# A change to a kernel

A Trainium2 kernel in raw Bass. Each change is traced through the code before it is run; then its result is given, and at the end why.

## The inputs

From the reference program:

~~~python
D_MODEL = 1024
BATCH = 1
SEQ = 256
DEPTH = 1
HEAD_DIM = 64
MIX_WIDTH = D_MODEL
A_WIDTH = D_MODEL // 4
A_HEADS = A_WIDTH // HEAD_DIM
A_DK = HEAD_DIM
A_DV = HEAD_DIM
B_WIDTH = D_MODEL // 2
B_BLOCKS = B_WIDTH // HEAD_DIM
B_CONV = 4
LRU_C = 8.0
C_WIDTH = MIX_WIDTH - A_WIDTH - B_WIDTH
C_HEADS = C_WIDTH // HEAD_DIM
C_DV = HEAD_DIM
C_DK = C_DV // 2
C_GATE_RANK = 16
C_GATE_NORM = 16.0
CHUNK = 64
D_FF = 2688
FFN_CONV = 3
EPS = 1e-6
F_FLOOR = 1e-20
IN_SIZES = (A_HEADS * A_DK, A_HEADS * A_DK, A_HEADS * A_DV, A_HEADS * A_DV,
            B_WIDTH, B_WIDTH,
            C_HEADS * C_DK, C_HEADS * C_DK, C_WIDTH, C_WIDTH, C_GATE_RANK)
IN_SPLITS = tuple(int(s) for s in np.cumsum(IN_SIZES)[:-1])
IN_COLS = int(sum(IN_SIZES))
DEPTH_2 = 2
BLK = 128
GRID_W = 64
WIN_HEADS = 4
WIN_KV_HEADS = 2
WINDOW = 128
MLA_HEADS = 4
MLA_Q_RANK = 256
MLA_KV_RANK = 128
MLA_NOPE = 64
MLA_ROPE = 32
MLA_V = 64
AX_HEADS = 4
AX_KV_HEADS = 2
DIFF_HEADS = 4
DIFF_QK = 32
def setup_inputs(seed=0):
    out = dict(first_inputs(seed))
    for name, value in second_inputs(seed + 1).items():
        if name != "x":
            out[name + "_2"] = value
    return out
def setup_inputs(seed=0):
    import zlib
    import numpy as np
    out = dict(_drawn_inputs(seed))
    spreads = {}
    factors = {'hgrn_norm': 3.765,
     'rg_b_a': 8.0,
     'rg_b_x': 4.866,
     'gla_b_gate': 4.128,
     'gla_norm': 3.719,
     'win_sink_2': 8.0,
     'mla_q_norm_2': 8.0,
     'mla_kv_norm_2': 8.0,
     'ax_q_norm_2': 8.0,
     'ax_k_norm_2': 8.0,
     'diff_subln_2': 8.0}
    for name, (base, spread) in spreads.items():
        noise = np.random.default_rng([zlib.crc32(name.encode()), seed]).standard_normal(out[name].shape)
        drawn = base * np.exp(spread * noise) if base else spread * noise
        out[name] = jnp.asarray(drawn.astype(out[name].dtype))
    for name, factor in factors.items():
        out[name] = (out[name] * factor).astype(out[name].dtype)
    return out
~~~

## The kernel

This version passes the check below. Parts that the changes do not touch are left out, as marked.

~~~python
from contextlib import ExitStack
import numpy as np
import concourse.bass as bass
from concourse import mybir
from concourse.alu_op_type import AluOpType as ALU
F32 = mybir.dt.float32
BF16 = mybir.dt.bfloat16
I32 = mybir.dt.int32
F32R = mybir.dt.float32r
ACT = mybir.ActivationFunctionType
X = mybir.AxisListType.X
P = 128
S = 256
M = S // P
D = 1024
KD = D // P
HALF = 512
HD = 64
A_Q, A_F, A_I, A_G, B_X, B_G, C_Q, C_K, C_V, C_G, C_LR = 0, 256, 512, 768, 1024, 1536, 2048, 2176, 2304, 2560, 2816
IN1 = 2832
LR_RANK = 16
DFF1 = 2688
FT1 = DFF1 // P
EPS1 = 1e-6
F_FLOOR = 1e-20
LEVELS = [1, 2, 4, 8, 16, 32, 64, 128]
CHUNK = 64
BANK_HEADS = [[(0, 0, 64, 0), (2, 0, 64, 1), (4, 0, 32, 2)],
# ... lines 29 to 31 left out
BANK_SLOT = [0, 3, 6, 7]
LAYERS = 2
IN2 = 2208
WIN_Q, WIN_K, WIN_V = 0, 256, 384
MLA_Q, MLA_KV, MLA_KR = 512, 768, 896
AX_Q, AX_V = 928, 1312
DF_Q, DF_K, DF_V = 1440, 1696, 1952
NOPE, ROPE = 64, 32
# ... lines 40 to 42 left out
ALPHA = float((2 * LAYERS) ** 0.25)
WCOLS = 256
# ... lines 45 to 55 left out
    def angles(pos, dim):
        inv = (np.float32(10000.0) ** (-np.arange(0, dim, 2, dtype=np.float32) / np.float32(dim))).astype(np.float32)
        a = pos.astype(np.float32)[:, None] * inv[None, :]
        return np.cos(a).astype(np.float32), np.sin(a).astype(np.float32)
# ... lines 60 to 76 left out
CONSTS = {"ident": (P, P), "win_bias": (P, M, 4, S), "dif_bias": (P, M, 4, S), "rope": (P, M, 6, 16),
          "masks": (P, 7, P), "keep": (P, 2, 3, S), "lam_init": (LAYERS, 2)}
class Counter:
    def __init__(self, nc, ctx, name):
        self.sem, self.n = ctx.enter_context(nc.semaphore(name)), 0
    def tick(self, ins, by=1):
        ins.then_inc(self.sem, by)
        self.n += by
        return (self, self.n)
def program(nc, A, C, out):
    ctx = ExitStack()
    with ctx:
        def sb(name, shape, dt=F32):
            return ctx.enter_context(nc.sbuf_tensor(name, shape, dt))
        pe, act, dve, pool, sp = nc.tensor, nc.scalar, nc.vector, nc.gpsimd, nc.sync
        bank = [ctx.enter_context(nc.psum_tensor(f"bank{i}", [P, HALF], F32)) for i in range(8)]
        counters = []
        def counter(name):
            counters.append(Counter(nc, ctx, name))
            return counters[-1]
        c_pe, c_act, c_dve, c_pool = (counter(n) for n in ("pe_steps", "act_steps", "dve_steps", "pool_steps"))
        c_gu = [counter(f"gate_up_loaded{i}") for i in range(2)]
        c_dn = [counter(f"down_loaded{i}") for i in range(2)]
        c_gu_hi = [counter(f"gate_up_hi{i}") for i in range(2)]
        c_dn_hi = [counter(f"down_hi{i}") for i in range(2)]
        c_gu_lo = [counter(f"gate_up_split{i}") for i in range(2)]
        c_dn_lo = [counter(f"down_split{i}") for i in range(2)]
        c_gate, c_up, c_down, c_conv, c_gelu, c_prod, c_ahi, c_alo = (counter(n) for n in (
            "gate_done", "up_done", "down_done", "conv_done", "nonlin_done", "product_done", "product_hi", "product_split"))
        c_par = counter("parameters_loaded")
        c_gain = counter("gains_loaded")
        c_gain2, c_row2, c_ln2 = counter("layer_gains_loaded"), counter("layer_rows_loaded"), counter("layer_ln_loaded")
        c_ident = counter("identity_loaded")
        c_uq = counter("mla_weights_loaded")
        c_row = counter("rows_loaded")
        c_lng = counter("ln_rows_loaded")
        c_out = counter("output_stored")
        def need(eng, *marks):
            best = {}
            for c, v in marks:
                best[id(c)] = (c, max(v, best.get(id(c), (c, 0))[1]))
            for c, v in best.values():
                if v > 0:
                    eng.wait_ge(c.sem, v)
        def did(eng, ins):
            return {id(pe): c_pe, id(act): c_act, id(dve): c_dve, id(pool): c_pool}[id(eng)].tick(ins)
        in_flight = []
        def land():
            need(sp, *in_flight)
            in_flight.clear()
        def fresh_counters():
            nc.all_engine_barrier()
            for c in counters:
                if c not in (c_gain, c_row, c_lng):
                    sp.sem_clear(c.sem)
                    c.n = 0
            for c in (*c_gu_lo, *c_dn_lo):
                sp.sem_inc(c.sem, 1)
                c.n = 1
            nc.all_engine_barrier()
            ring_state.update(next=0, staged_free=[[], []], split_free=[[], []], dn_staged_free=[[], []], dn_split_free=[[], []])
            x_ok.clear()
        st_gu = [sb(f"st_gu{i}", [P, KD * WCOLS]) for i in range(2)]
        hi_gu = [sb(f"hi_gu{i}", [P, KD * WCOLS], F32R) for i in range(2)]
        lo_gu = [sb(f"lo_gu{i}", [P, KD * WCOLS], F32R) for i in range(2)]
        st_dn = [sb(f"st_dn{i}", [P, D]) for i in range(2)]
        hi_dn = [sb(f"hi_dn{i}", [P, D], F32R) for i in range(2)]
        lo_dn = [sb(f"lo_dn{i}", [P, D], F32R) for i in range(2)]
        x = sb("x", [P, M, D])
        n = sb("n", [P, M, D])
        xTh = sb("xTh", [P, KD, S], F32R)
        xTl = sb("xTl", [P, KD, S], F32R)
        proj = sb("proj", [P, M, IN2])
        act32 = sb("act32", [P, 2, S])
        actTh = sb("actTh", [P, 2, S], F32R)
        actTl = sb("actTl", [P, 2, S], F32R)
        nonlin = sb("nonlin", [P, 2, S])
        conv = sb("conv", [P, 2, S])
        ident = sb("ident", [P, P])
        zeros = sb("zeros", [P, HALF], BF16)
        rows = sb("rows", [P, P])
        rows2 = sb("rows2", [P, P])
        par1 = sb("par1", [P, 60])
        parc = sb("parc", [P, 4, FT1])
        lnT = sb("lnT", [P, 6, KD])
        gb = sb("gb", [P, 2, D])
        stats = sb("stats", [P, M, 2, 6])
        mv = sb("mv", [P, M, 2])
        ms = sb("ms", [P, M])
        sd = sb("sd", [P, M])
        rs = sb("rs", [P, M])
        nmr = sb("nmr", [P, M])
        gbo = sb("gbo", [P, M, D])
        big = sb("big", [P, 12900])
        class Carve:
            def __init__(self):
                self.at = 0
            def __call__(self, *shape):
                size = int(np.prod(shape))
                v = big[:, self.at:self.at + size]
                self.at += size
                assert self.at <= 12900, self.at
                if len(shape) == 2:
                    v = v.rearrange("p (a b) -> p a b", a=shape[0])
                if len(shape) == 3:
                    v = v.rearrange("p (a b c) -> p a b c", a=shape[0], b=shape[1])
                if len(shape) == 4:
                    v = v.rearrange("p (a b c d) -> p a b c d", a=shape[0], b=shape[1], c=shape[2])
                return v
        def bc(ap, axis, count):
            shape = list(ap.shape)
            shape.insert(axis, count)
            return ap.unsqueeze(axis).to_broadcast(shape)
        def all_partitions(ap1d, width):
            return ap1d.rearrange("(a n) -> a n", a=1).to_broadcast([P, width])
        ring_state = {"next": 0, "staged_free": [[], []], "split_free": [[], []], "dn_staged_free": [[], []], "dn_split_free": [[], []]}
        def mm3(o, lhs, rhs, start, stop, **kw):
            pe.matmul(o, lhs[0], rhs[0], start=start, stop=False, **kw)
            pe.matmul(o, lhs[0], rhs[1], start=False, stop=False, **kw)
            return pe.matmul(o, lhs[1], rhs[0], start=False, stop=stop, **kw)
        def prepare(dram, width=WCOLS, low_by=dve):
            i = ring_state["next"]
            ring_state["next"] = 1 - i
            need(sp, *ring_state["staged_free"][i])
            v = st_gu[i][:, :].rearrange("p (k n) -> p k n", k=KD)
            ld = c_gu[i].tick(sp.dma_start(v[:, :, 0:width], dram.rearrange("(k p) n -> p k n", p=P)), 16)
            hv = hi_gu[i][:, :].rearrange("p (k n) -> p k n", k=KD)
            lv = lo_gu[i][:, :].rearrange("p (k n) -> p k n", k=KD)
            need(act, ld, *ring_state["split_free"][i])
            h = c_gu_hi[i].tick(act.activation(hv[:, :, 0:width], v[:, :, 0:width], ACT.Copy))
            need(low_by, h)
            lo = c_gu_lo[i].tick(low_by.tensor_tensor(lv[:, :, 0:width], v[:, :, 0:width], hv[:, :, 0:width].bitcast(F32), ALU.subtract))
            ring_state["staged_free"][i] = [lo]
            return i, lo, width, hv, lv
# ... lines 211 to 231 left out
            def high(k):
                ps = temps[k % 4] if bias else bank[4 + k % 4][:, 0:S]
                need(act, full_ok[k])
                hi = xTh[:, k, :]
                hi_ok[k] = did(act, act.activation(hi, ps, ACT.Copy, scale=gain(k)) if gain and not bias else act.activation(hi, ps, ACT.Copy))
# ... lines 237 to 260 left out
            def add(m, h):
                xs = x[:, m, h * HALF:(h + 1) * HALF]
                if added:
                    need(dve, added[m], *x_ok)
                    xd[m, h] = did(dve, dve.scalar_tensor_tensor(out=xs, in0=xs, scalar=alpha, in1=bank[2 * m + h][:, :],
                                                                 op0=ALU.mult, op1=ALU.add))
            def statistics(m, h):
                need(dve, *([xd[m, h]] if added else []))
                bn[m, h] = did(dve, dve.bn_stats(stats[:, m, h, :], x[:, m, h * HALF:(h + 1) * HALF]))
# ... lines 270 to 282 left out
            def scales(m, k):
                one = slice(m, m + 1)
                need(dve, k)
                k = did(dve, dve.reciprocal(rs[:, one], sd[:, one]))
                if centred:
                    need(dve, k)
                    k = did(dve, dve.scalar_tensor_tensor(out=nmr[:, one], in0=mv[:, m, 0:1], scalar=-1.0, in1=rs[:, one], op0=ALU.mult, op1=ALU.mult))
                return k
# ... lines 291 to 324 left out
        def update_x(*ready):
            nonlocal x_ok
            need(pool, *ready)
            for m in range(M):
                k = did(pool, pool.tensor_tensor(x[:, m, :], n[:, m, :], gb[:, 0, :], ALU.mult))
                need(pool, k)
                k = did(pool, pool.tensor_tensor(x[:, m, :], x[:, m, :], gb[:, 1, :], ALU.add))
            x_ok = [k]
        def token_chunk(prepared, out_of, ready):
            slot, split, width, hv, lv = prepared
            need(pe, split, *ready)
            ts = []
            for m in range(M):
                ms_ = slice(m * P, (m + 1) * P)
                for k in range(KD):
                    i = mm3(out_of(m), (xTh[:, k, ms_], xTl[:, k, ms_]), (hv[:, k, 0:width], lv[:, k, 0:width]), k == 0, k == KD - 1)
                ts.append(did(pe, i))
            ring_state["split_free"][slot] = [ts[-1]]
            return ts
        def out_product(w_dram, ahead, ready):
            chunks = list(ahead)
            for c in range(D // WCOLS):
                ts = token_chunk(chunks[c], lambda m: bank[2 * m + c // 2][:, (c % 2) * WCOLS:(c % 2 + 1) * WCOLS], ready)
                if c + 2 < D // WCOLS:
                    chunks.append(prepare(w_dram[:, (c + 2) * WCOLS:(c + 3) * WCOLS]))
            return ts
        def gu_view(buf, i):
            return buf[i][:, :].rearrange("p (w k n) -> p w k n", w=2, k=KD)
        def ffn_loads(gate_w, up_w, down_w):
            ring_state["next"] = 0
            for t in range(2):
                need(sp, *ring_state["staged_free"][t])
                for w, dram in ((0, gate_w), (1, up_w)):
                    c_gu[t].tick(sp.dma_start(gu_view(st_gu, t)[:, w], dram(t).rearrange("(k p) n -> p k n", p=P)), 16)
            for t in range(2):
                need(sp, *ring_state["dn_staged_free"][t])
                c_dn[t].tick(sp.dma_start(st_dn[t][:, :], down_w(t)), 16)
        def first_high(t, gu):
            loaded, hi_c, staged, hi, free = (c_gu, c_gu_hi, st_gu, hi_gu, "split_free") if gu else (c_dn, c_dn_hi, st_dn, hi_dn, "dn_split_free")
            need(act, (loaded[t], loaded[t].n), *ring_state[free][t])
            hi_c[t].tick(act.activation(hi[t][:, :], staged[t][:, :], ACT.Copy))
        def first_low(eng, t, gu):
            hi_c, lo_c, staged, hi, lo = (c_gu_hi, c_gu_lo, st_gu, hi_gu, lo_gu) if gu else (c_dn_hi, c_dn_lo, st_dn, hi_dn, lo_dn)
            need(eng, (hi_c[t], hi_c[t].n))
            lo_c[t].tick(eng.tensor_tensor(lo[t][:, :], staged[t][:, :], hi[t][:, :].bitcast(F32), ALU.subtract))
        def ffn_ahead(*weights):
            ffn_loads(*weights)
            for t in range(2):
                first_high(t, True)
                first_low(pool, t, True)
            first_high(0, False)
        def ffn_ahead_rest():
            first_low(dve, 0, False)
            first_high(1, False)
            first_low(dve, 1, False)
        def ffn(gate_w, up_w, down_w, tiles, ready, convolved):
            base = {id(c): c.n for c in counters}
            turns = -(-tiles // 2)
            def at(c, count):
                return base[id(c)] + count
            need(pe, *ready)
            for b in range(4):
                pe.matmul(bank[b][:, :], zeros[:, 0:P], zeros[:, :], start=True, stop=False, skip_group_check=True)
            need(dve, *ready)
            need(act, *ready)
            def split_next(it, t, which):
                if which == "gu":
                    act.wait_ge(c_gu[t].sem, at(c_gu[t], it * 32 + 32))
                    act.wait_ge(c_up.sem, at(c_up, it * 2 + t + 1))
                    act.activation(hi_gu[t][:, :], st_gu[t][:, :], ACT.Copy).then_inc(c_gu_hi[t].sem, 1)
                    dve.wait_ge(c_gu_hi[t].sem, at(c_gu_hi[t], it + 1))
                    dve.tensor_tensor(lo_gu[t][:, :], st_gu[t][:, :], hi_gu[t][:, :].bitcast(F32), ALU.subtract).then_inc(c_gu_lo[t].sem, 1)
                else:
                    act.wait_ge(c_dn[t].sem, at(c_dn[t], it * 16 + 16))
                    act.wait_ge(c_down.sem, at(c_down, it * 2 + t + 1))
                    act.activation(hi_dn[t][:, :], st_dn[t][:, :], ACT.Copy).then_inc(c_dn_hi[t].sem, 1)
                    dve.wait_ge(c_dn_hi[t].sem, at(c_dn_hi[t], it + 1))
                    dve.tensor_tensor(lo_dn[t][:, :], st_dn[t][:, :], hi_dn[t][:, :].bitcast(F32), ALU.subtract).then_inc(c_dn_lo[t].sem, 1)
            summed = []
            def turn(it, here, ahead, last=False):
                for t in range(ahead):
                    sp.wait_ge(c_gu_lo[t].sem, at(c_gu_lo[t], it))
                    for w, dram in ((0, gate_w), (1, up_w)):
                        sp.dma_start(gu_view(st_gu, t)[:, w], dram(it * 2 + (2 + t)).rearrange("(k p) n -> p k n", p=P)).then_inc(c_gu[t].sem, 16)
                for t in range(ahead):
                    sp.wait_ge(c_dn_lo[t].sem, at(c_dn_lo[t], it))
                    sp.dma_start(st_dn[t][:, :], down_w(it * 2 + (2 + t))).then_inc(c_dn[t].sem, 16)
                for t in range(here):
                    g, u = bank[4 + t], bank[6 + t]
                    hv, lv = gu_view(hi_gu, t), gu_view(lo_gu, t)
                    pe.wait_ge(c_gu_lo[t].sem, at(c_gu_lo[t], it))
                    for w, b, c in ((0, g, c_gate), (1, u, c_up)):
                        for k in range(KD):
                            i = mm3(b[:, 0:S], (hv[:, w, k, :], lv[:, w, k, :]), (xTh[:, k, :], xTl[:, k, :]), k == 0, k == KD - 1)
                        i.then_inc(c.sem, 1)
                    act.wait_ge(c_gate.sem, at(c_gate, it * 2 + t + 1))
                    if convolved:
                        tap_at = (lambda tap: parc[:, tap, bass.ds(it * 2 + t, 1)])
                        act.activation(conv[:, t, :], g[:, 0:S], ACT.Identity, scale=tap_at(2), bias=tap_at(3)).then_inc(c_conv.sem, 1)
                        for tap in (1, 0):
                            lag = 2 - tap
                            cs = conv[:, t, lag:S]
# ... lines 427 to 441 left out
                    if t < ahead:
                        split_next(it, t, "gu")
                for t in range(here):
                    pe.wait_ge(c_alo.sem, at(c_alo, it * 2 + t + 1))
                    pe.wait_ge(c_dn_lo[t].sem, at(c_dn_lo[t], it))
                    for m in range(M):
                        for h in range(2):
                            hs = slice(h * HALF, (h + 1) * HALF)
                            ts = slice(m * P, (m + 1) * P)
                            i = mm3(bank[2 * m + h][:, :], (actTh[:, t, ts], actTl[:, t, ts]), (hi_dn[t][:, hs], lo_dn[t][:, hs]),
                                    False, last and t == here - 1, skip_group_check=True)
                        if last and t == here - 1:
                            summed.append(did(pe, i))
                    if not last:
                        i.then_inc(c_down.sem, 1)
                for t in range(ahead):
                    split_next(it, t, "dn")
            act.preload_act_table(ACT.Gelu_apprx_tanh if convolved else ACT.Silu)
            with nc.Fori(0, tiles // 2 - 1) as it:
                turn(it, 2, 2)
            turn(tiles // 2 - 1, 2, tiles % 2, tiles % 2 == 0)
            if tiles % 2:
                turn(tiles // 2, 1, 0, True)
            act.preload_act_table(ACT.Sqrt)
            for t in range(2):
                uses = (tiles + 1 - t) // 2 - 1
                for cs, per in ((c_gu, 32), (c_dn, 16), (c_gu_hi, 1), (c_dn_hi, 1), (c_gu_lo, 1), (c_dn_lo, 1)):
                    cs[t].n += per * uses
            for c, per in ((c_gate, 1), (c_up, 1), (c_gelu, 1), (c_prod, 1), (c_ahi, 1), (c_alo, 1), (c_conv, 3 if convolved else 0)):
                c.n += per * tiles
            c_down.n += tiles - (tiles % 2 or 2)
            t = summed[-1]
            ring_state.update(next=0, staged_free=[[(c_gu_lo[i], c_gu_lo[i].n)] for i in range(2)], split_free=[[t], [t]],
                              dn_staged_free=[[(c_dn_lo[i], c_dn_lo[i].n)] for i in range(2)], dn_split_free=[[t], [t]])
            return summed
        def layer_vectors(l):
            for name, width in (("mla_q_norm_2", 256), ("mla_kv_norm_2", 128), ("ax_q_norm_2", 64), ("ax_k_norm_2", 64),
                                ("diff_subln_2", 64), ("win_sink_2", 4)):
                c_gain2.tick(sp.dma_start(gv[name], all_partitions(A[name][l], width)), 16)
            c_gain2.tick(sp.dma_start(gv["lam"], all_partitions(A["diff_lambda_2"][l].rearrange("a b -> (a b)"), 128)), 16)
            c_gain2.tick(sp.dma_start(gv["init"], all_partitions(C["lam_init"][l], 2)), 16)
            c_row2.tick(sp.dma_start(rows[0:24, :], A["ln_g_2"][l].rearrange("a (k p) -> (a k) p", p=P)), 16)
            c_row2.tick(sp.dma_start(rows[24:48, :], A["ln_b_2"][l].rearrange("a (k p) -> (a k) p", p=P)), 16)
            in_flight.extend([(c_gain2, c_gain2.n), (c_row2, c_row2.n)])
        def swiglu_weights(l, i):
            wgu, wd = A["ffn_w_gu_2"][l, i], A["ffn_w_down_2"][l, i]
            return (lambda j: wgu[:, bass.ds(j * P, P)], lambda j: wgu[:, bass.ds(j * P + DFF2, P)],
                    lambda j: wd[bass.ds(j * P, P), :])
        def layer(l):
            update_x()
            t = did(pe, pe.transpose(bank[4][:, 0:48], rows[0:48, :], ident[0:48, 0:48]))
            need(dve, t)
            ln_ok = did(dve, dve.tensor_copy(lnT[:, :, :].rearrange("p a b -> p (a b)"), bank[4][:, 0:48]))
            need(act, ln_ok)
            def ln_rows(i, free):
                need(sp, *free)
                c_ln2.tick(sp.dma_start(gb[:, 0, :], all_partitions(A["ln_g_2"][l, i], D)), 16)
                return c_ln2.tick(sp.dma_start(gb[:, 1, :], all_partitions(A["ln_b_2"][l, i], D)), 16)
            gb_in = ln_rows(0, x_ok)
            summed = ffn(*swiglu_weights(l, 0), FT2, [ln_ok], False)
            W2 = A["w_in_2"][l]
            starts = list(range(0, IN2, WCOLS))
            def w_in_chunk(c, **kw):
                return prepare(W2[:, starts[c]:min(starts[c] + WCOLS, IN2)], min(WCOLS, IN2 - starts[c]), **kw)
            prepared = [w_in_chunk(0, low_by=pool), w_in_chunk(1, low_by=pool)]
            done = norm(summed, ALPHA, EPS2, True, lambda k: lnT[:, 0, k:k + 1], lambda k: lnT[:, 3, k:k + 1], token_gain=gb_in)
            freed = [list(done), list(done)]
            chunk_ok = []
            for ci, c0 in enumerate(starts):
                width = min(WCOLS, IN2 - c0)
                b0 = 2 * (ci % 2)
                t = token_chunk(prepared[ci], lambda m: bank[b0 + m][:, 0:width], freed[ci % 2])
                need(dve, t[0])
                need(act, t[1])
                k1 = did(dve, dve.tensor_copy(proj[:, 0, c0:c0 + width], bank[b0][:, 0:width]))
                k2_ = did(act, act.activation(proj[:, 1, c0:c0 + width], bank[b0 + 1][:, 0:width], ACT.Copy))
                freed[ci % 2] = [k1, k2_]
                chunk_ok += [k1, k2_]
                if ci + 2 < len(starts):
                    prepared.append(w_in_chunk(ci + 2))
            W2o = A["w_out_2"][l]
            out_ahead = [prepare(W2o[:, c * WCOLS:(c + 1) * WCOLS]) for c in range(2)]
            wuq3 = st_dn[0][:, 0:768].rearrange("p (k n) -> p k n", k=2)
            wukv2 = st_dn[1][:, 0:HALF]
            need(sp, *ring_state["dn_staged_free"][0], *ring_state["dn_staged_free"][1])
            uq_in = c_uq.tick(sp.dma_start(wuq3, A["mla_w_uq_2"][l].rearrange("(k p) n -> p k n", p=P)), 16)
            ukv_in = c_uq.tick(sp.dma_start(wukv2, A["mla_w_ukv_2"][l]), 16)
            gb_in = ln_rows(1, x_ok)
            lp = gv["lam"].rearrange("p (a b) -> p a b", a=4)
            lsum, lexp, lam = small[:, 0, 0:2], small[:, 1, 0:2], small[:, 2, 0:1]
            k = did(dve, dve.tensor_tensor(sq2[:, 0:64].rearrange("p (a b) -> p a b", a=2), lp[:, 0:4:2, :], lp[:, 1:4:2, :], ALU.mult))
            need(dve, k)
            k = did(dve, dve.tensor_reduce(lsum, sq2[:, 0:64].rearrange("p (a b) -> p a b", a=2), X, ALU.add))
            need(act, k)
            k = did(act, act.activation(lexp, lsum, ACT.Exp))
            need(dve, k)
            k = did(dve, dve.tensor_tensor(lam, lexp[:, 0:1], lexp[:, 1:2], ALU.subtract))
            need(dve, k)
            lam_ok = did(dve, dve.tensor_tensor(lam, lam, gv["init"][:, 0:1], ALU.add))
            nsink = small[:, 3, 0:4]
            sink_ok = did(dve, dve.tensor_scalar(nsink, gv["win_sink_2"], -1.0, None, ALU.mult))
            mq = n[:, :, 0:384].rearrange("p m (h d) -> p m h d", d=96)
            mkk = n[:, :, 384:768].rearrange("p m (h d) -> p m h d", d=96)
            mv_ = n[:, :, 768:1024].rearrange("p m (h d) -> p m h d", d=HD)
            hr = hq[:, :, 8:16]
            mark = {}
            tr_free = {6: tuple(done), 7: tuple(done)}
            def sums_of_squares():
                need(act, *chunk_ok)
                for m in range(M):
                    did(act, act.activation(cn[m][:, 0:256], proj[:, m, MLA_Q:MLA_Q + 256], ACT.Square, accum_out=hq[:, m, 0:1]))
                    k = did(act, act.activation(cn[m][:, 256:384], proj[:, m, MLA_KV:MLA_KV + 128], ACT.Square, accum_out=hq[:, m, 1:2]))
                mark["sq"] = k
                for m in range(M):
                    need(dve, (c_dve, c_dve.n))
                    k = did(dve, dve.tensor_tensor(sq2, proj[:, m, AX_Q:AX_Q + 384], proj[:, m, AX_Q:AX_Q + 384], ALU.mult))
                    need(dve, k)
                    k = did(dve, dve.tensor_reduce(hq[:, m, 2:8], sq2.rearrange("p (h d) -> p h d", d=HD), X, ALU.add))
            def rstd():
                need(dve, mark["sq"], (c_dve, c_dve.n))
                did(dve, dve.tensor_scalar(hr[:, :, 0:1], hq[:, :, 0:1], 1.0 / 256, EPS2, ALU.mult, ALU.add))
                did(dve, dve.tensor_scalar(hr[:, :, 1:2], hq[:, :, 1:2], 1.0 / 128, EPS2, ALU.mult, ALU.add))
                k = did(dve, dve.tensor_scalar(hr[:, :, 2:8], hq[:, :, 2:8], 1.0 / HD, EPS2, ALU.mult, ALU.add))
                need(act, k)
                mark["sd"] = did(act, act.activation(hr, hr, ACT.Sqrt))
            def latents():
                need(dve, mark["sd"])
                k = did(dve, dve.reciprocal(hr, hr))
                need(dve, k)
                for m in range(M):
                    did(dve, dve.scalar_tensor_tensor(out=cn[m][:, 0:256], in0=proj[:, m, MLA_Q:MLA_Q + 256], scalar=hr[:, m, 0:1],
                                                      in1=gv["mla_q_norm_2"], op0=ALU.mult, op1=ALU.mult))
                    mark["cn"] = did(dve, dve.scalar_tensor_tensor(out=cn[m][:, 256:384], in0=proj[:, m, MLA_KV:MLA_KV + 128],
                                                                   scalar=hr[:, m, 1:2], in1=gv["mla_kv_norm_2"], op0=ALU.mult, op1=ALU.mult))
            def axial_gains():
                need(pool, *chunk_ok, mark["cn"])
                for m in range(M):
                    axh = proj[:, m, AX_Q:AX_Q + 384].rearrange("p (h d) -> p h d", d=HD)
                    k = did(pool, pool.tensor_tensor(axh, axh, bc(hr[:, m, 2:8], 2, HD), ALU.mult))
                    need(pool, k)
                    did(pool, pool.tensor_tensor(axh[:, 0:4], axh[:, 0:4], bc(gv["ax_q_norm_2"], 1, 4), ALU.mult))
                    did(pool, pool.tensor_tensor(axh[:, 4:6], axh[:, 4:6], bc(gv["ax_k_norm_2"], 1, 2), ALU.mult))
            def latents_T():
                for j in range(3):
                    b = 6 + j % 2
                    need(pe, mark["cn"], *tr_free[b])
                    for m in range(M):
                        i = pe.transpose(bank[b][:, m * P:(m + 1) * P], cn[m][:, j * P:(j + 1) * P], ident[:, :])
                    t = did(pe, i)
                    need(act, t)
                    mark["cT"] = did(act, act.activation(cT[:, j, :], bank[b][:, 0:S], ACT.Copy))
                    tr_free[b] = (mark["cT"],)
            def up_projections(m):
                need(pe, mark["cT"], uq_in, ukv_in, *tr_free[6], *tr_free[7])
                for k_ in range(2):
                    pe.matmul(bank[6][:, 0:384], cT[:, k_, m * P:(m + 1) * P], wuq3[:, k_, :], start=(k_ == 0), stop=(k_ == 1))
                t = did(pe, pe.matmul(bank[7][:, :], cT[:, 2, m * P:(m + 1) * P], wukv2, start=True, stop=True))
                ring_state["dn_staged_free"] = [[t], [t]]
                need(act, t, *x_ok)
# ... lines 601 to 607 left out
            def rotate(m, a, b_, cosv, sinv, heads):
                t1, t2 = (rt[:, m, z, 0:16 * heads].rearrange("p (h d) -> p h d", d=16) for z in range(2))
                cv, sv = bc(cosv, 1, heads), bc(sinv, 1, heads)
                need(pool, (c_pool, c_pool.n))
                did(pool, pool.tensor_tensor(t1, a, sv, ALU.mult))
                k = did(pool, pool.tensor_tensor(t2, b_, sv, ALU.mult))
                need(pool, k)
                did(pool, pool.tensor_tensor(a, a, cv, ALU.mult))
                k = did(pool, pool.tensor_tensor(b_, b_, cv, ALU.mult))
                need(pool, k)
                did(pool, pool.tensor_tensor(a, a, t2, ALU.subtract))
                return did(pool, pool.tensor_tensor(b_, b_, t1, ALU.add))
            def rotations(m):
                rp = rope[:, m, :].rearrange("p (a b) -> p a b", a=6)
                axh = proj[:, m, AX_Q:AX_Q + 384].rearrange("p (h d) -> p h d", d=HD)
                for hf in range(2):
                    mark["ax"] = rotate(m, axh[:, :, 32 * hf:32 * hf + 16], axh[:, :, 32 * hf + 16:32 * hf + 32],
                                        rp[:, 2 + hf, :], rp[:, 4 + hf, :], 6)
                kr = proj[:, m, MLA_KR:MLA_KR + 32].rearrange("p (a b) -> p a b", a=2)
                k = rotate(m, kr[:, 0:1, :], kr[:, 1:2, :], rp[:, 0, :], rp[:, 1, :], 1)
                need(pool, k, mark["up"])
                did(pool, pool.tensor_copy(mkk[:, m, :, 64:96], bc(proj[:, m, MLA_KR:MLA_KR + 32], 1, 4)))
                mark["mla"] = rotate(m, mq[:, m, :, 64:80], mq[:, m, :, 80:96], rp[:, 0, :], rp[:, 1, :], 4)
# ... lines 631 to 634 left out
            def views(kind):
                if kind == "win":
                    return ([(lambda m, h=h: proj[:, m, WIN_Q + h * HD:WIN_Q + (h + 1) * HD]) for h in range(4)],
                            [(lambda m, h=h: proj[:, m, WIN_K + h * HD:WIN_K + (h + 1) * HD]) for h in range(2)], HD)
                if kind == "mla":
                    return ([(lambda m, h=h: mq[:, m, h, :]) for h in range(4)], [(lambda m, h=h: mkk[:, m, h, :]) for h in range(4)], 96)
                if kind == "ax":
                    return ([(lambda m, h=h: proj[:, m, AX_Q + h * HD:AX_Q + (h + 1) * HD]) for h in range(4)],
                            [(lambda m, h=h: proj[:, m, AX_Q + 256 + h * HD:AX_Q + 256 + (h + 1) * HD]) for h in range(2)], HD)
                return ([(lambda m, h=h: proj[:, m, DF_Q + h * HD:DF_Q + (h + 1) * HD]) for h in range(4)],
                        [(lambda m, h=h: proj[:, m, DF_K + h * HD:DF_K + (h + 1) * HD]) for h in range(4)], HD)
# ... lines 646 to 679 left out
            def stage0(u):
# ... lines 681 to 685 left out
                for z in range(2):
# ... lines 687 to 691 left out
                    i = pe.matmul(bank[i2][:, z * S:(z + 1) * S], q_[r0:r0 + dim, qh, m * P:(m + 1) * P], k_[r0:r0 + dim, kh, :],
                                  start=True, stop=True)
                    if kind == "dif" and z == 0:
                        need(pe, did(pe, i))
# ... lines 696 to 710 left out
                else:
                    src = s3
                k = did(dve, dve.tensor_reduce(nm, src, X, ALU.max, negate=True))
                need(dve, k)
                if kind == "win":
# ... lines 716 to 787 left out
            need(act, sink_ok)
            transposes("win")
            for u in range(len(units) + 2):
                if u < len(units):
                    stage0(u)
                    if u + 3 < len(units) and units[u + 3][0] not in ready_t:
                        while pieces and units[u + 3][0] in ("ax", "mla"):
                            pieces.pop(0)()
                        transposes(units[u + 3][0])
                if 1 <= u <= len(units):
                    stage1(u - 1)
                if 2 <= u:
                    o_ok = stage2(u - 2)
                if pieces:
                    pieces.pop(0)()
            need(dve, o_ok)
            for m in range(M):
                d3 = om[m][:, 768:1024]
                need(dve, (c_dve, c_dve.n))
                k = did(dve, dve.tensor_tensor(sq2[:, 0:256], d3, d3, ALU.mult))
                need(dve, k)
                k = did(dve, dve.tensor_reduce(hq[:, m, 0:4], sq2[:, 0:256].rearrange("p (h d) -> p h d", d=HD), X, ALU.add))
            need(dve, k)
            k = did(dve, dve.tensor_scalar(hq[:, :, 0:4], hq[:, :, 0:4], 1.0 / HD, EPS2, ALU.mult, ALU.add))
            need(act, k)
            k = did(act, act.activation(hq[:, :, 0:4], hq[:, :, 0:4], ACT.Sqrt))
            need(dve, k)
            k = did(dve, dve.reciprocal(hq[:, :, 0:4], hq[:, :, 0:4]))
            need(dve, k)
            k = did(dve, dve.tensor_scalar(hq[:, :, 0:4], hq[:, :, 0:4], gv["init"][:, 1:2], None, ALU.mult))
            need(dve, k)
            for m in range(M):
                d3 = om[m][:, 768:1024].rearrange("p (h d) -> p h d", d=HD)
                k = did(dve, dve.tensor_tensor(d3, d3, bc(hq[:, m, 0:4], 2, HD), ALU.mult))
                need(dve, k)
                k = did(dve, dve.tensor_tensor(d3, d3, bc(gv["diff_subln_2"], 1, 4), ALU.mult))
            ct = transpose_tiles(gbo, None, None, [k], extra=(*tr_free[6], *tr_free[7]))
            summed = out_product(W2o, out_ahead, [*ct, *[z for d_ in (bank_s, bank_t) for v in d_.values() for z in v]])
            ffn_ahead(*swiglu_weights(l, 1))
            done = norm(summed, ALPHA, EPS2, True, lambda k: lnT[:, 1, k:k + 1], lambda k: lnT[:, 4, k:k + 1], token_gain=gb_in)
            ffn_ahead_rest()
            need(sp, *ct)
            layer_vectors((l + 1) % LAYERS)
            in_flight.append(ln_rows(2, x_ok))
            summed = ffn(*swiglu_weights(l, 1), FT2, done, False)
            ffn_ahead(*swiglu_weights((l + 1) % LAYERS, 0))
            norm(summed, ALPHA, EPS2, True, lambda k: lnT[:, 2, k:k + 1], lambda k: lnT[:, 5, k:k + 1])
            ffn_ahead_rest()
            land()
        def scatter_rows(dst_rows, at, dram1d, count):
            c_row.tick(pool.dma_start(dst_rows[at:at + count, :], dram1d.rearrange("(a n) -> a n", n=P)), 16)
        ident_in = c_ident.tick(sp.dma_start(ident[:, :], C["ident"]), 16)
        k0 = did(pool, pool.memset(zeros[:, :], 0.0))
        c = Carve()
        o_tok = n
        ig = proj[:, :, 0:D]
        gq, gk, lf = c(3, S), c(3, S), c(3, S)
        cum = c(2, 3, S)
        dd, ee = c(3 * S), c(3 * S)
        sil = big[:, c.at:c.at + 4 * S].rearrange("p (a b) -> p a b", a=4)
        qs = c(2, 3, S)
        ks = c(2, 3, S)
        zf = ks[:, 0, 0:2, :]
        keep_at = c.at
        scoreT = [c(8, P) for _ in range(3)]
        keep = big[:, keep_at:keep_at + 2 * 3 * S].rearrange("p (a b c) -> p a b c", a=2, b=3)
        masks = c(7, P)
        gain_bc = proj[:, 0, 1552:2064].rearrange("p (a b) -> p a b", a=2)
        hsum, hrs = c(M, 8), c(M, 8)
        PARS = [("norm_mix", 8), ("norm_ffn", 8), ("norm_final", 8), ("rg_b_a", 4), ("rg_b_x", 4), ("rg_lambda", 4),
                ("rg_conv_w", 16), ("rg_conv_b", 4), ("gla_b_gate", 1), ("hgrn_lower_bounds", 2)]
        off, at = {}, 0
        for name, count in PARS:
            v = A[name]
            v = v if len(v.shape) == 1 else (v.rearrange("a n -> (a n)") if len(v.shape) == 2 else v.rearrange("a b n -> (a b n)"))
            scatter_rows(rows, at, v, count)
            off[name] = at
            at += count
        n_par = at
        scatter_rows(rows2, 0, A["ffn_conv_w"].rearrange("a b n -> (a b n)"), 3 * FT1)
        scatter_rows(rows2, 3 * FT1, A["ffn_conv_b"].rearrange("a n -> (a n)"), FT1)
        rows_in = (c_row, c_row.n)
        def load_x(m):
            return c_out.tick(sp.dma_start(x[:, m, :], A["x"][0, m * P:(m + 1) * P, :]), 16)
        x_in = [load_x(m) for m in range(M)]
        x_in = [x_in[-1]]
        par_in = []
        par_in.append(c_par.tick(sp.dma_start(masks, C["masks"].bitcast(F32)), 16))
        par_in.append(c_par.tick(sp.dma_start(keep, C["keep"]), 16))
        par_in.append(c_gain.tick(pool.dma_start(gain_bc[:, 0, :], all_partitions(A["hgrn_norm"][0], 256)), 16))
        par_in.append(c_gain.tick(pool.dma_start(gain_bc[:, 1, :], all_partitions(A["gla_norm"][0], 256)), 16))
        need(pe, ident_in, rows_in)
        pe.transpose(bank[0][:, 0:n_par], rows[0:n_par, :], ident[0:n_par, 0:n_par])
        t = did(pe, pe.transpose(bank[0][:, P:P + 4 * FT1], rows2[0:4 * FT1, :], ident[0:4 * FT1, 0:4 * FT1]))
        need(dve, t)
        did(dve, dve.tensor_copy(par1[:, 0:n_par], bank[0][:, 0:n_par]))
        par_ok = did(dve, dve.tensor_copy(parc[:, :, :].rearrange("p a b -> p (a b)"), bank[0][:, P:P + 4 * FT1]))
        def col(name, i=0, count=1):
            return par1[:, off[name] + i:off[name] + i + count]
# ... lines 887 to 891 left out
        W = A["w_in"][0]
        prepared = [prepare(W[:, A_Q:A_Q + 256]), prepare(W[:, A_F:A_F + 256])]
        hT_ok = norm([], 1.0, EPS1, False, lambda k: col("norm_mix", k), None)
        spl = c(4)
        e1 = did(act, act.activation(spl, col("rg_lambda", 0, 4), ACT.Exp, scale=-1.0))
# ... lines 897 to 915 left out
        def xp(b):
            return xpv[:, b // 2, b % 2, :]
# ... lines 918 to 934 left out
        def t_block(chunk, c0, width, b, evacuate):
            slot, split, _, hv, lv = chunk
            need(pe, split)
            need(pe, *t_freed.get(b, ()))
            for k in range(KD):
                i = mm3(bank[b][:, 0:S], (hv[:, k, c0:c0 + P], lv[:, k, c0:c0 + P]), (xTh[:, k, :], xTl[:, k, :]), k == 0, k == KD - 1)
            t = did(pe, i)
            ring_state["split_free"][slot] = [t]
            e = evacuate(bank[b][0:width, 0:S], t)
            t_freed[b] = (e,)
            return t, e
        def copy_by(eng, dst, scale=None):
            def go(src, t):
                need(eng, t)
                if eng is dve:
                    return did(dve, dve.tensor_copy(dst, src) if scale is None else dve.tensor_scalar(dst, src, scale, None, ALU.mult))
                return did(act, act.activation(dst, src, ACT.Copy) if scale is None else act.activation(dst, src, ACT.Copy, scale=scale))
            return go
        need(pe, *hT_ok)
        _, q0 = t_block(prepared[0], 0, P, 4, copy_by(dve, gq[:, 0, :]))
        _, q1 = t_block(prepared[0], P, P, 5, copy_by(act, gq[:, 1, :]))
        prepared.append(prepare(W[:, C_Q:C_Q + 256]))
        _, f0 = t_block(prepared[1], 0, P, 6, copy_by(dve, zf[:, 0, :]))
        _, f1 = t_block(prepared[1], P, P, 7, copy_by(act, zf[:, 1, :]))
        prepared.append(prepare(W[:, C_LR:C_LR + LR_RANK], LR_RANK))
        _, q2 = t_block(prepared[2], 0, P, 4, copy_by(dve, gq[:, 2, :], 32 ** -0.5))
        _, k2 = t_block(prepared[2], P, P, 5, copy_by(act, gk[:, 2, :]))
        _, l0 = t_block(prepared[3], 0, LR_RANK, 6, copy_by(dve, lr[0:LR_RANK, :]))
        rest = [A_I, A_G, C_V, C_G, B_X, B_X + 256, B_G, B_G + 256]
        prepared = [prepare(W[:, c0:c0 + WCOLS]) for c0 in rest[0:2]]
        need(act, f0, f1)
        sg = did(act, act.activation(ee[:, 0:512], zf.rearrange("p a b -> p (a b)"), ACT.Sigmoid))
# ... lines 967 to 974 left out
        need(pe, *t_freed[7])
        t = did(pe, pe.matmul(bank[7][:, 0:S], wup[0:LR_RANK, :], lr[0:LR_RANK, :], start=True, stop=True))
        need(dve, t)
        z2 = dd[:, 0:S]
# ... lines 979 to 998 left out
        for j in range(4):
            b0 = 2 * (j % 2)
            t = token_chunk(prepared[j], lambda m: bank[b0 + m][:, 0:WCOLS], [t_freed[b0]] if b0 in t_freed else [])
            for m in range(M):
                need(act, t[m])
                ig_ok = did(act, act.activation(ig[:, m, j * 256:j * 256 + 256], bank[b0 + m][:, 0:WCOLS], ACT.Copy))
            t_freed[b0] = ig_ok
            prepared.append(prepare(W[:, rest[j + 2]:rest[j + 2] + WCOLS]))
        need(act, zx)
        for j in range(4):
            for z in range(2):
                b = 2 * (j % 2) + z
                dst = xp(b)[:, 3:3 + S] if j < 2 else gbt[:, b, :]
                t, bg = t_block(prepared[4 + j], z * P, P, 4 + b, copy_by(act, dst))
                bx = bg if j < 2 else bx
            if j + 6 < len(rest):
                prepared.append(prepare(W[:, rest[j + 6]:rest[j + 6] + WCOLS]))
        out_ahead = [prepare(A["w_out"][0][:, c0:c0 + WCOLS]) for c0 in (0, WCOLS)]
        need(dve, bx)
# ... lines 1018 to 1024 left out
        for b in range(4):
            pe.matmul(bank[4 + b // 2][:, (b % 2) * S:(b % 2 + 1) * S], wab[:, 0, b, :], xc[:, b, :], start=True, stop=True)
            i = pe.matmul(bank[6 + b // 2][:, (b % 2) * S:(b % 2 + 1) * S], wab[:, 1, b, :], xc[:, b, :], start=True, stop=True)
        t = did(pe, i)
        need(dve, t)
# ... lines 1030 to 1072 left out
        for lev in range(len(LEVELS) + 1):
# ... lines 1074 to 1097 left out
            for kt, qt, dst in pairs:
# ... lines 1099 to 1101 left out
                for r in range(3):
                    for b in range(4):
                        if r < len(BANK_HEADS[b]):
                            head, base, rws, blk = BANK_HEADS[b][r]
                            i = pe.matmul(bank[bs[b]][:, r * P:(r + 1) * P], kk[base:base + rws, blk, kt * P:(kt + 1) * P],
                                          qq[base:base + rws, blk, qt * P:(qt + 1) * P], start=True, stop=True)
                t = did(pe, i)
                need(dve, t)
# ... lines 1110 to 1125 left out
        for m in range(M):
            for b in range(4):
                for r, (head, _, _, _) in enumerate(BANK_HEADS[b]):
# ... lines 1129 to 1131 left out
                    if m:
                        pe.matmul(o, scoreT[2][:, sl, :], ig[:, 0, v0:v0 + HD], start=True, stop=False)
                    i = pe.matmul(o, scoreT[m][:, sl, :], ig[:, m, v0:v0 + HD], start=(m == 0), stop=True)
        t = did(pe, i)
        sq = dd[:, 0:512]
# ... lines 1137 to 1162 left out
        need(pe, k)
        for j, dst in enumerate((0, 1, 6, 7)):
            b = 4 + j
            for m in range(M):
                i = pe.transpose(bank[b][:, m * P:(m + 1) * P], o_tok[:, m, j * P:(j + 1) * P], ident[:, :])
            t = did(pe, i)
            need(act, t)
            k = did(act, act.activation(xTh[:, dst, :], bank[b][:, 0:S], ACT.Copy))
            need(dve, k)
            k = did(dve, dve.tensor_tensor(xTl[:, dst, :], bank[b][:, 0:S], xTh[:, dst, :].bitcast(F32), ALU.subtract))
        summed = out_product(A["w_out"][0], out_ahead, [k, rg_ok])
        c2 = Carve()
        win_bias, dif_bias = c2(M, 4, S), c2(M, 4, S)
        rope = c2(M, 6 * 16)
        qT, kT = c2(4, S), c2(4, S)
        qT2, kT2 = c2(4, S), c2(4, S)
        cT = c2(3, S)
        pb = c2(2, 512)
        ptb = c2(2, 512)
        small = c2(16, 8)
        sq2 = c2(384)
        cn = [t_[:, :, :].rearrange("p a b -> p (a b)")[:, 0:384] for t_ in (conv, nonlin)]
        rt = act32[:, :, :].rearrange("p a b -> p (a b)")[:, 0:384].rearrange("p (a b c) -> p a b c", a=M, b=2)
        gains = c2(256 + 128 + 64 + 64 + 64 + 4 + 128 + 2)
        hq = c2(M, 16)
        SCALE_A, SCALE_B, SCALE_C, SCALE_D = HD ** -0.5, (NOPE + ROPE) ** -0.5, HD ** -0.5, 32 ** -0.5
        gv, at = {}, 0
        for name, width in (("mla_q_norm_2", 256), ("mla_kv_norm_2", 128), ("ax_q_norm_2", 64), ("ax_k_norm_2", 64),
                            ("diff_subln_2", 64), ("win_sink_2", 4), ("lam", 128), ("init", 2)):
            gv[name] = gains[:, at:at + width]
            at += width
        Wg, Wv, Wd = A["ffn_w_gate"][0], A["ffn_w_val"][0], A["ffn_w_down"][0]
        geglu = (lambda j: Wg[:, bass.ds(j * P, P)], lambda j: Wv[:, bass.ds(j * P, P)], lambda j: Wd[bass.ds(j * P, P), :])
        ffn_ahead(*geglu)
        hT_ok = norm(summed, 1.0, EPS1, False, lambda k: col("norm_ffn", k), None)
        ffn_ahead_rest()
        need(pool, *hT_ok)
        zb = did(pool, pool.memset(gb[:, 1, :], 0.0))
        need(sp, *hT_ok)
        c_par.tick(sp.dma_start(win_bias, C["win_bias"]), 16)
        c_par.tick(sp.dma_start(dif_bias, C["dif_bias"]), 16)
        c_par.tick(sp.dma_start(rope, C["rope"].rearrange("p m a b -> p m (a b)")), 16)
        in_flight.append(c_par.tick(sp.dma_start(gb[:, 0, :], all_partitions(A["norm_final"], D)), 16))
        layer_vectors(0)
        summed = ffn(*geglu, FT1, hT_ok, True)
        ffn_ahead(*swiglu_weights(0, 0))
        norm(summed, 1.0, EPS1, False, lambda k: col("norm_final", k), None)
        ffn_ahead_rest()
        land()
        with nc.Fori(0, LAYERS) as l:
            fresh_counters()
            layer(l)
        gb_in, n_ok = (c_ln2, c_ln2.n), [(c_act, c_act.n), (c_dve, c_dve.n)]
        for m in range(M):
            for h in range(2):
                e = pool if (m, h) == (1, 1) else dve
                part = (slice(None), m, slice(h * HALF, (h + 1) * HALF))
                need(e, gb_in, *n_ok)
                k = did(e, e.tensor_tensor(x[part], n[part], gb[:, 0, h * HALF:(h + 1) * HALF], ALU.mult))
                need(e, k)
                k = did(e, e.tensor_tensor(x[part], x[part], gb[:, 1, h * HALF:(h + 1) * HALF], ALU.add))
                need(sp, k)
                t = c_out.tick(sp.dma_start(out[0, m * P:(m + 1) * P, h * HALF:(h + 1) * HALF], x[part]), 16)
        need(sp, t)
_INS = ["x", "norm_mix", "w_in", "hgrn_lower_bounds", "hgrn_norm", "rg_conv_w", "rg_conv_b", "rg_w_a", "rg_b_a", "rg_w_x",
        "rg_b_x", "rg_lambda", "gla_w_gate_up", "gla_b_gate", "gla_norm", "w_out", "norm_ffn", "ffn_w_gate", "ffn_w_val",
        "ffn_conv_w", "ffn_conv_b", "ffn_w_down", "norm_final", "w_in_2", "win_sink_2", "mla_q_norm_2", "mla_w_uq_2",
        "mla_kv_norm_2", "mla_w_ukv_2", "ax_q_norm_2", "ax_k_norm_2", "diff_lambda_2", "diff_subln_2", "w_out_2",
        "ffn_w_gu_2", "ffn_w_down_2", "ln_g_2", "ln_b_2"]
def kernel(**inputs):
    import numpy as _np
    import concourse.bacc as _bacc
    from concourse.bass_utils import run_bass_kernel_spmd as _run
    nc = _bacc.Bacc("TRN2", target_bir_lowering=False, num_devices=1)
    arrays, aps, consts = {}, {}, {}
    for name in _INS:
        a = _np.ascontiguousarray(inputs[name])
        arrays[f"in_{name}"] = a
        aps[name] = nc.dram_tensor(f"in_{name}", a.shape, mybir.dt.from_np(a.dtype), kind="ExternalInput").ap()
    for name, a in constants().items():
        arrays[f"const_{name}"] = a
        consts[name] = nc.dram_tensor(f"const_{name}", a.shape, mybir.dt.from_np(a.dtype), kind="ExternalInput").ap()
    out = nc.dram_tensor("out", (1, S, D), F32, kind="ExternalOutput").ap()
    program(nc, aps, consts, out)
    r = _run(nc, [arrays], core_ids=[0])
    return r.results[0]["out"]
~~~

## The check

Each version is built for the chip and then run in the instruction-level simulator with its race detector on. The run must end, and the outputs must be finite and agree with the reference within bounds. A version can fail by a data race, a semaphore race, a deadlock, NaN or inf, wrong values, a read of memory that it has not written, or a refusal by the build. The simulator fills memory that was never written with NaN and refuses most reads of bytes that still belong to an earlier tile.

## Change 1, to the kernel above

~~~diff
--- before.py
+++ after.py
@@ -130,9 +130,8 @@
                 if c not in (c_gain, c_row, c_lng):
                     sp.sem_clear(c.sem)
                     c.n = 0
-            for c in (*c_gu_lo, *c_dn_lo):
-                sp.sem_inc(c.sem, 1)
-                c.n = 1
+            sp.sem_inc(c_gu_lo[0].sem, 1)
+            c_gu_lo[0].n = 1
             nc.all_engine_barrier()
             ring_state.update(next=0, staged_free=[[], []], split_free=[[], []], dn_staged_free=[[], []], dn_split_free=[[], []])
             x_ok.clear()
@@ -369,14 +368,12 @@
             lo_c[t].tick(eng.tensor_tensor(lo[t][:, :], staged[t][:, :], hi[t][:, :].bitcast(F32), ALU.subtract))
         def ffn_ahead(*weights):
             ffn_loads(*weights)
-            for t in range(2):
-                first_high(t, True)
-                first_low(pool, t, True)
-            first_high(0, False)
+            first_high(0, True)
+            first_low(pool, 0, True)
         def ffn_ahead_rest():
-            first_low(dve, 0, False)
-            first_high(1, False)
-            first_low(dve, 1, False)
+            for t, gu in ((1, True), (0, False), (1, False)):
+                first_high(t, gu)
+                first_low(dve, t, gu)
         def ffn(gate_w, up_w, down_w, tiles, ready, convolved):
             base = {id(c): c.n for c in counters}
             turns = -(-tiles // 2)
@@ -489,6 +486,7 @@
                     lambda j: wd[bass.ds(j * P, P), :])
         def layer(l):
             update_x()
+            ffn_ahead_rest()
             t = did(pe, pe.transpose(bank[4][:, 0:48], rows[0:48, :], ident[0:48, 0:48]))
             need(dve, t)
             ln_ok = did(dve, dve.tensor_copy(lnT[:, :, :].rearrange("p a b -> p (a b)"), bank[4][:, 0:48]))
@@ -503,8 +501,9 @@
             starts = list(range(0, IN2, WCOLS))
             def w_in_chunk(c, **kw):
                 return prepare(W2[:, starts[c]:min(starts[c] + WCOLS, IN2)], min(WCOLS, IN2 - starts[c]), **kw)
-            prepared = [w_in_chunk(0, low_by=pool), w_in_chunk(1, low_by=pool)]
+            prepared = [w_in_chunk(0, low_by=pool)]
             done = norm(summed, ALPHA, EPS2, True, lambda k: lnT[:, 0, k:k + 1], lambda k: lnT[:, 3, k:k + 1], token_gain=gb_in)
+            prepared.append(w_in_chunk(1))
             freed = [list(done), list(done)]
             chunk_ok = []
             for ci, c0 in enumerate(starts):
@@ -832,7 +831,6 @@
             summed = ffn(*swiglu_weights(l, 1), FT2, done, False)
             ffn_ahead(*swiglu_weights((l + 1) % LAYERS, 0))
             norm(summed, ALPHA, EPS2, True, lambda k: lnT[:, 2, k:k + 1], lambda k: lnT[:, 5, k:k + 1])
-            ffn_ahead_rest()
             land()
         def scatter_rows(dst_rows, at, dram1d, count):
             c_row.tick(pool.dma_start(dst_rows[at:at + count, :], dram1d.rearrange("(a n) -> a n", n=P)), 16)
@@ -1207,7 +1205,6 @@
         summed = ffn(*geglu, FT1, hT_ok, True)
         ffn_ahead(*swiglu_weights(0, 0))
         norm(summed, 1.0, EPS1, False, lambda k: col("norm_final", k), None)
-        ffn_ahead_rest()
         land()
         with nc.Fori(0, LAYERS) as l:
             fresh_counters()
~~~

### Trace

1. The hunks, in diff order:
   - `fresh_counters`: four preset increments become one, `c_gu_lo[0]` = 1. `c_gu_lo[1]` and both `c_dn_lo` stay at 0.
   - `ffn_ahead`: keeps the loads and the split of gate/up slot 0 (`st_gu[0]`, `hi_gu[0]`, `lo_gu[0]`). It drops the split of slot 1 and the high half of down slot 0.
   - `ffn_ahead_rest`: now splits gu 1, dn 0 and dn 1, high on `act`, low on `dve`.
   - `layer`: calls `ffn_ahead_rest()` after `update_x()`, inside the loop and after the clear.
   - `layer`: `w_in_chunk(1)` moves after `norm`, and its low half moves from `pool` to `dve`.
   - End of `layer`: `ffn_ahead_rest()` removed before `land()`.
   - Before the `Fori`: `ffn_ahead_rest()` removed before `land()`.

2. Presets against recorded counts. After `fresh_counters`, `c_gu_lo[0].n = 1` matches the slot 0 split done before the barrier. `ffn_ahead_rest()` then ticks `c_gu_lo[1]`, `c_dn_lo[0]` and `c_dn_lo[1]` from 0 to 1. `ffn` takes `base = {id(c): c.n ...}` after that, so all four low bases are 1. For it=0, `pe.wait_ge(c_gu_lo[t].sem, at(c_gu_lo[t], it))` waits for 1 on either slot. Slot 0 has the preset and slot 1 the dve split. The low counts agree.

3. High counts. `first_high` ticks `c_gu_hi[1]`, `c_dn_hi[0]` and `c_dn_hi[1]` to 1, while `c_gu_hi[0]` stays 0. For it=0, `split_next` waits for base+1: 1 for slot 0 and 2 for the others. Each slot's next high split supplies exactly that value. For a middle trip it=5 the values are 6 and 7, again one increment per trip. No hang comes from these counts.

4. The moved `w_in_chunk(1)`. After `ffn`, `ring_state["next"]` is 0, so chunk 0 takes slot 0 and chunk 1 takes slot 1. Its load waits for `c_gu_lo[1]` through `staged_free`, its `act` copy waits for `ld` and the last PE mark, and its `dve` subtract waits for `h`. `token_chunk(prepared[1])` waits for `split`. None of these waits depends on a later use of chunk 1, so no cycle appears in the printed lines. Parts of `norm` are left out, but the moved preparation follows them on each queue.

5. The geglu FFN. `ffn_ahead(*geglu)`, `norm`, then `ffn_ahead_rest()` all run before any clear. `c_gu[1].n` is then the real value after the two loads of 16. `need(act, (loaded[t], loaded[t].n), ...)` therefore waits for both transfers. `dve` waits for the high split before subtracting. This use is ordered.

6. The same pair across the clear. Before the loop, `ffn_ahead(*swiglu_weights(0, 0))` calls `ffn_loads`, which issues two 16-increment DMAs on `c_gu[0]`, two on `c_gu[1]`, one on `c_dn[0]` and one on `c_dn[1]`. The question is who waits for each before `sp.sem_clear(c.sem)`.
   - `c_gu[0]`: `first_high(0, True)` waits on `act` for the full count.
   - `c_gu[1]`, `c_dn[0]`, `c_dn[1]`: their `first_high` calls were the waits, and all three have left the region before the barrier.

7. Could `land()` stand in? It executes `need(sp, *in_flight)`. The list is filled with the `norm_final` row on `c_par`, with `c_gain2` and `c_row2`, and inside a layer with the `ln_rows(2, ...)` mark on `c_ln2`. `ffn_loads` never extends it. None of those marks names `c_gu[1]` or `c_dn[*]`. Sharing the SP queue does not help here either: the DMAs behind those marks were issued before these loads of `ffn_loads`, so waiting for them shows nothing about the loads.

8. Could the barrier stand in? `nc.all_engine_barrier()` brings the engines together, but the transfers run on the SDMA engines and their increments arrive at completion. No printed line makes any engine wait for those three semaphores first. The loop over `counters` skips only `c_gain`, `c_row` and `c_lng`, so `c_gu[1]`, `c_dn[0]` and `c_dn[1]` are cleared while nothing orders their 32, 16 and 16 increments before the clear. An increment landing after the clear would also leave a stale value: `split_next` on slot 1 waits for `at(c_gu[1], 32)` = 32 with base 0, and old increments could help meet it.

9. The reads after the clear. `c.n = 0` was set, so `first_high(1, True)` calls `need(act, (c_gu[1], 0))`. `need` skips it through `if v > 0`, and `split_free` was reset to empty. `act` thus reads `st_gu[1]` (2048 fp32 per partition) with no wait on its load. The same holds for `st_dn[0]` and `st_dn[1]`. This is a data race by ordering, even if the norm usually lasts longer than the transfers. It comes after the clear in program order and behind the second barrier.

10. The back edge repeats the pattern. At the end of each of the two trips, `ffn_ahead` loads the next weights, `norm` and `land()` run, and the next trip clears the same three counters with no wait on them. Slot 0 stays covered by its `act` wait and the pool split, as far as the barrier carries them.

11. Weighing. Counts, ring slots and the moved chunk hold together. The fault is that the waits on `c_gu[1]`, `c_dn[0]` and `c_dn[1]` now sit behind the clear, where they have turned into waits for 0. Two consequences follow on every schedule: a clear unordered with DMA increments, then unordered reads of the staged weights. The clear at the first entry of the loop is met first, so a semaphore race is the forecast. A data race report on `st_gu[1]` is the near alternative, should the detector pass over the clear.

Verdict before the run: it fails with a semaphore race (chance of passing: 4 in 100).

### Result

The version failed with a semaphore race.

~~~text
SemaphoreRace: SP (I-2733) clears semaphore 105:gate_up_loaded1 from 480 to 0 but is not ordered after these increments of it, which may then land after it:
  SP (I-2570) (incremented it to 464)
  SP (I-2571) (incremented it to 480)
~~~

## Trying a fix

Steps 6 to 8 found this: the two increments named, to 464 and 480, are the last loads of `ffn_ahead(*swiglu_weights(0, 0))`, since slot 1 stands at 128 + 32 + 288 = 448 before them. `land()` must wait for `c_gu[1]` and both `c_dn`, at both its calls.

~~~diff
--- before.py
+++ after.py
@@ -123,5 +123,5 @@
         in_flight = []
         def land():
-            need(sp, *in_flight)
+            need(sp, *in_flight, *((c, c.n) for c in (c_gu[1], *c_dn)))
             in_flight.clear()
         def fresh_counters():
~~~

`sp` now waits for the full counts of all three semaphores before the barrier and the clear. The barrier carries that order to `act`, so the zero-count waits in `ffn_ahead_rest()` become harmless and the staged reads are ordered too. The loop's last trip is covered by the same line. The awaited counts are reached by loads already issued, so no cycle arises. The left-out lines of `norm` remain a small risk for the moved `w_in_chunk(1)`. Chance of passing: 91 in 100.

The patched version passed the check.

The run confirms that the wait in `land()` removes the reported race and that no other fault shows in the simulator; the patched version was not run on a chip. It cures the fault: all three pending load counts are reached before the barrier and the clear. The moved splits stay behind the clear. Those loads can no longer run across the barrier, which the clear of their semaphores forbids in any case. `ffn_ahead` could instead extend `in_flight` with the three marks (not run). The two named increments are the last loads on `c_gu[1]`, not the last of `ffn_ahead`: the two down loads come after them in `ffn_loads`.

## Why change 1 failed

The deciding rule, from the message, is that a clear must be ordered after the increments. The Trainium skill's DMA page adds that the increments land as each engine's data lands, and that issue on one queue gives no completion order.

Before the change, the `first_high` calls waited on `act` for the full counts, ahead of the barrier. A chip could be harmed by a late increment or an early read, depending on timing (not run).

The trace in hindsight. The forecast was right. Step 6 decided it: it matched each load of `ffn_loads` to its wait and found three counters whose waits had moved past the clear. Steps 7 and 8 then ruled out `land()` and the barrier. Step 10 counts one clear too many: the second trip has no next trip, so the back edge meets one clear. Step 4 leaned on the left-out part of `norm`, and the patched version's pass supports it. The result settles which fault is met first. Step 9's second fault, the unordered reads, was not reported; the patched version does not have it, since SP's waits and the barrier precede those reads. The same clear on `c_dn[0]` and `c_dn[1]` follows from the code, but the message does not name it.

To carry over. When a change moves a consumer past a semaphore clear or a counter reset, list every DMA still counting on the cleared semaphores and find the wait for its full count that remains before the clear. Check also that the moved wait has not become a skipped wait for 0.
